# A change to a kernel

A Trainium2 kernel in Tile. Each change is traced through the code before it is run; then its result is given, and at the end why.

## The inputs

From the reference program:

~~~python
D_MODEL = 1024
BATCH = 1
SEQ = 256
DEPTH = 2
DEC_BATCH = 1
DEC_SEQ = 512
PAST_LEN = 128
HEAD_DIM = 64
N_HEADS = D_MODEL // HEAD_DIM
N_HEADS_NA = N_HEADS // 4
N_HEADS_DIL = N_HEADS - N_HEADS_NA
D_NA = N_HEADS_NA * HEAD_DIM
D_DIL = N_HEADS_DIL * HEAD_DIM
GRID_W = 64
NA_ROWS = 8
NA_COLS = 16
NA_Q_COLS = 16
NA_K_COLS = NA_Q_COLS + NA_COLS
DIL_PATTERNS = ((128, 1), (512, 4), (2048, 16))
DIL_BLOCK = 64
N_EXPERTS = 16
EXPERT_FF = D_MODEL
CAPACITY_FACTOR = 2
RMS_EPS = 1e-6
kernel_name = 'hybrid_na_dilated_ec_encoder'
_drawn_inputs = setup_inputs
def setup_inputs(seed: int = 0) -> dict:
    key = jax.random.key(seed)
    ks = jax.random.split(key, 14)
    f32 = jnp.float32
    nrm = jax.random.normal
    return {
        'x_prompt': nrm(ks[0], (BATCH, SEQ, D_MODEL), f32),
        'x_sample': nrm(ks[1], (DEC_BATCH, DEC_SEQ, D_MODEL), f32),
        'norm1': 1.0 + 0.01 * nrm(ks[2], (DEPTH, D_MODEL), f32),
        'w_in': nrm(ks[3], (DEPTH, D_MODEL, 3 * D_MODEL), f32) * D_MODEL ** -0.5,
        'rpb': 0.1 * nrm(ks[4], (DEPTH, N_HEADS_NA, 2 * NA_ROWS - 1, 2 * NA_COLS - 1), f32),
        'gain_na': 1.0 + 0.01 * nrm(ks[5], (DEPTH, D_NA), f32),
        'gain_dil': 1.0 + 0.01 * nrm(ks[6], (DEPTH, D_DIL), f32),
        'w_out': nrm(ks[7], (DEPTH, D_MODEL, D_MODEL), f32) * D_MODEL ** -0.5,
        'norm2': 1.0 + 0.01 * nrm(ks[8], (DEPTH, D_MODEL), f32),
        'w_router': nrm(ks[9], (DEPTH, D_MODEL, N_EXPERTS), f32) * D_MODEL ** -0.5,
        'w_gate': nrm(ks[10], (DEPTH, N_EXPERTS, D_MODEL, EXPERT_FF), f32) * D_MODEL ** -0.5,
        'w_up': nrm(ks[11], (DEPTH, N_EXPERTS, D_MODEL, EXPERT_FF), f32) * D_MODEL ** -0.5,
        'w_down': nrm(ks[12], (DEPTH, N_EXPERTS, EXPERT_FF, D_MODEL), f32) * EXPERT_FF ** -0.5,
        'final_norm': 1.0 + 0.01 * nrm(ks[13], (D_MODEL,), f32),
    }
def setup_inputs(seed=0):
    import zlib
    import numpy as np
    out = dict(_drawn_inputs(seed))
    spreads = {}
    factors = {'norm1': 2.983, 'gain_na': 6.731, 'gain_dil': 5.375, 'norm2': 5.581, 'final_norm': 5.495}
    for name, (base, spread) in spreads.items():
        noise = np.random.default_rng([zlib.crc32(name.encode()), seed]).standard_normal(out[name].shape)
        drawn = base * np.exp(spread * noise) if base else spread * noise
        out[name] = __import__('jax').numpy.asarray(drawn.astype(out[name].dtype))
    for name, factor in factors.items():
        out[name] = (out[name] * factor).astype(out[name].dtype)
    return out
~~~

## The kernel

This version passes the check below.

~~~python
from contextlib import ExitStack
from itertools import chain
import numpy as np
import concourse.bass as bass
import concourse.tile as tile
from concourse import mybir
F32 = mybir.dt.float32
F32R = mybir.dt.float32r
U32 = mybir.dt.uint32
AF = mybir.ActivationFunctionType
OP = mybir.AluOpType
AX = mybir.AxisListType
D = 1024
KT = D // 128
DEPTH = 2
HEADS = 16
DH = 64
NA_HEADS = 4
EXPERTS = 16
FF = 1024
EPS = 1e-6
SP, SS = 256, 512
NTOK = SS + SP
CAP_S, CAP_P = 2 * SS // EXPERTS, 2 * SP // EXPERTS
CAP = CAP_S + CAP_P
TW = 2 * SS - 128
BIG = -1.0e30
PAD = 14
UNITS = [("v", 0), ("qk", 0), ("qk", 1), ("qk", 2), ("v", 1), ("qk", 3), ("qk", 4), ("v", 2),
         ("qk", 5), ("qk", 6), ("v", 3), ("qk", 7)]
TILES = NTOK // 128
TRUNKS = ((0, SS), (SS, NTOK))
class Stream:
    def __init__(self, nc):
        self.nc = nc
        self.load, self.chunks, self.parts = [], [], {}
        self.loaded = self.split = 0
    def add(self, pool, src, parts, size, hilo, ahead):
        first = len(self.chunks)
        self.chunks += [(len(self.load), i) for i in range(parts)]
        self.load.append([pool, src, parts, size, hilo, ahead, None])
        return first
    def prefetch(self, n):
        while self.loaded < min(n, len(self.load)):
            e = self.load[self.loaded]
            e[6] = e[0]().tile([128, e[2] * e[3]], F32, name="raw")
            self.dma = self.nc.sync.dma_start(e[6], e[1])
            self.loaded += 1
    def convert(self, n):
        nc = self.nc
        while self.split < min(n, len(self.chunks)):
            g, i = self.chunks[self.split]
            self.prefetch(g + 1)
            _, _, parts, size, hilo, ahead, raw = self.load[g]
            w = raw[:, i * size:(i + 1) * size]
            hi, lo = (p.tile([128, size], F32R, name=n) for p, n in zip(hilo, ("hi", "lo")))
            nc.scalar.activation(hi, w, AF.Copy)
            nc.vector.tensor_sub(lo, w, hi.bitcast(F32))
            self.parts[self.split] = (hi, lo)
            self.split += 1
            if i == parts - 1:
                self.prefetch(g + 1 + ahead)
    def get(self, i, ahead):
        self.convert(i + 1 + ahead)
        return self.parts.pop(i)
def drain(*gens):
    for g in gens:
        for _ in g:
            pass
class Clock:
    now = 0.0
def conduct(main, sides, clock):
    due = [0.0] * len(sides)
    done = set()
    def step(i):
        d = next(sides[i], -1)
        if d == -1:
            done.add(i)
        return d
    for c in main:
        clock.now += c
        for i in range(len(sides)):
            due[i] = min(due[i] + c, 0.5)
            while due[i] > 0 and i not in done:
                d = step(i)
                if d is None or d == -1:
                    break
                due[i] -= d
    while len(done) < len(sides):
        clock.now += 0.2
        for i in range(len(sides)):
            if i not in done:
                step(i)
class Kernel:
    def __init__(self, ctx, tc, a):
        self.tc, self.nc, self.a = tc, tc.nc, a
        nc = self.nc
        self.const = ctx.enter_context(tc.tile_pool(name="const", bufs=1))
        self.dram = ctx.enter_context(tc.tile_pool(name="dram", bufs=1, space=bass.MemoryType.DRAM))
        ctx.enter_context(tc.manual_schedule())
        self.ident = self.const.tile([128, 128], F32, name="ident")
        nc.scalar.dma_start(self.ident, a["ident"])
        self.half = self.const.tile([128, 16], F32, name="half")
        nc.gpsimd.memset(self.half, -0.5)
        self.gcol = self.const.tile([128, DEPTH, KT], F32, name="gcol")
        nc.gpsimd.dma_start(self.gcol, a["gains"])
        self.wr = self.const.tile([128, DEPTH, KT, EXPERTS], F32, name="wr")
        nc.gpsimd.dma_start(self.wr, a["w_router"])
        self.xres = self.dram.tile([NTOK, D], F32, name="xres")
        self.table = self.dram.tile([NTOK, D], F32, name="table")
        self.ws = Stream(nc)
    def psum(self, tag, shape=(128, 512)):
        return self.pp.tile(list(shape), F32, name=tag, bufs=1 if tag in ("av", "o") else 2)
    def pool(self, st, name, bufs=1, side="left"):
        return st.enter_context(self.tc.tile_pool(name=name, bufs=bufs, reuse_waits="tile", side=side))
    def x_rows(self, l, t):
        return (self.a["x"] if l == 0 else self.xres)[t * 128:(t + 1) * 128]
    def rstd(self, pool, ss, n, scale):
        nc = self.nc
        v = pool.tile([128, n], F32, name="var", bufs=4)
        nc.vector.tensor_scalar(v, ss, scale, EPS, op0=OP.mult, op1=OP.add)
        r = pool.tile([128, n], F32, name="rstd", bufs=4)
        nc.gpsimd.tensor_tensor(r, v, self.half[:, :n], op=OP.pow)
        return r
    def bcast(self, pool, row, name):
        t = pool.tile([128, D], F32, name=name)
        self.nc.gpsimd.dma_start(t, bass.AP(tensor=row.tensor, offset=row.offset, ap=[[0, 128], [1, D]]))
        return t
    def norm_tile(self, pool, x, g, out):
        nc = self.nc
        ss = pool.tile([128, 1], F32, name="ss", bufs=4)
        nc.scalar.activation(out, x, AF.Square, accum_out=ss)
        r = self.rstd(pool, ss, 1, 1.0 / D)
        nc.vector.scalar_tensor_tensor(out, x, r, g, op0=OP.mult, op1=OP.mult)
    def norm1(self, l, pool, hT):
        nc = self.nc
        g = self.bcast(pool, self.a["norm1"][l:l + 1], "g1")
        xs, hs, rs = {}, {}, {}
        def load(t):
            if t < TILES:
                xs[t] = pool.tile([128, D], F32, name="x", bufs=4)
                nc.scalar.dma_start(xs[t], self.x_rows(l, t))
        def statistics(t):
            if t < TILES:
                hs[t] = pool.tile([128, D], F32, name="xn", bufs=3)
                ss = pool.tile([128, 1], F32, name="ss", bufs=4)
                nc.scalar.activation(hs[t], xs[t], AF.Square, accum_out=ss)
                rs[t] = self.rstd(pool, ss, 1, 1.0 / D)
        for t in range(4):
            load(t)
        statistics(0)
        statistics(1)
        for t in range(TILES):
            h, s = hs[t], slice(t * 128, (t + 1) * 128)
            nc.vector.scalar_tensor_tensor(h, xs[t], rs[t], g, op0=OP.mult, op1=OP.mult)
            load(t + 4)
            for b in range(2):
                p = self.psum("tp")
                for k in range(4):
                    c = (4 * b + k) * 128
                    nc.tensor.transpose(p[:, k * 128:(k + 1) * 128], h[:, c:c + 128], self.ident)
                p = p.rearrange("p (k c) -> p k c", k=4)
                ks = slice(4 * b, 4 * b + 4)
                nc.scalar.activation(hT[0][:, ks, s], p, AF.Copy)
                nc.vector.tensor_sub(hT[1][:, ks, s], p, hT[0][:, ks, s].bitcast(F32))
            statistics(t + 2)
            yield
    def x_stationary(self, p, hT, s, ws):
        nc = self.nc
        for k, (hi, lo) in enumerate(ws):
            nc.tensor.matmul(p, hT[0][:, k, s], hi, start=k == 0, stop=False)
            nc.tensor.matmul(p, hT[0][:, k, s], lo, start=False, stop=False)
            nc.tensor.matmul(p, hT[1][:, k, s], hi, start=False, stop=k == KT - 1)
            yield k
    def project(self, first, pool, hT, qk, vs, norms):
        nc = self.nc
        for n, (kind, i) in enumerate(UNITS):
            self.units = n
            c = first + 2 * n
            if kind == "qk":
                out = [pool.tile([128, NTOK], F32R, name=f"qk{j}", bufs=2) for j in range(4)]
                for a in range(2):
                    hi, lo = (w.rearrange("p (k c) -> p k c", k=KT) for w in self.ws.get(c + a, 2))
                    h, r = out[2 * a], out[2 * a + 1]
                    f = DH ** -0.5 if a == 0 else 1.0
                    for t0, t1 in TRUNKS:
                        s = slice(t0, t1)
                        p = self.psum("pj")[:, :t1 - t0]
                        for k in range(KT):
                            nc.tensor.matmul(p, hi[:, k, :], hT[0][:, k, s], start=k == 0, stop=False)
                            nc.tensor.matmul(p, hi[:, k, :], hT[1][:, k, s], start=False, stop=False)
                            nc.tensor.matmul(p, lo[:, k, :], hT[0][:, k, s], start=False, stop=k == KT - 1)
                            self.units += (t1 - t0) / NTOK / 16
                            if k < KT - 1:
                                yield (t1 - t0) / 800
                        nc.scalar.activation(h[:, s], p, AF.Copy, scale=f)
                        nc.vector.scalar_tensor_tensor(r[:, s], p, f, h[:, s].bitcast(F32),
                                                       op0=OP.mult, op1=OP.subtract)
                        if a == 1 and t1 == NTOK:
                            qk[i] = out
                        yield (t1 - t0) / 800
            else:
                ws = []
                for a in range(2):
                    hi, lo = (w.rearrange("p (k c) -> p k c", c=256) for w in self.ws.get(c + a, 1))
                    ws += [(hi[:, k, :], lo[:, k, :]) for k in range(KT // 2)]
                v = pool.tile([128, TILES, 4, 2, DH], F32R, name="v", bufs=2)
                for t in range(TILES):
                    if t == 0:
                        next(norms, None)
                    p = self.psum("pj")[:, :256]
                    for k in self.x_stationary(p, hT, slice(t * 128, (t + 1) * 128), ws):
                        if k == 1:
                            next(norms, None)
                        self.units += 1 / (KT * TILES)
                        if k < KT - 1:
                            yield 0.32
                    pv = p.rearrange("p (h d) -> p h d", h=4)
                    nc.scalar.activation(v[:, t, :, 0, :], pv, AF.Copy)
                    nc.vector.tensor_sub(v[:, t, :, 1, :], pv, v[:, t, :, 0, :].bitcast(F32))
                    if t == TILES - 1:
                        vs[i] = v
                    yield 0.32
    def mixer(self, l, pool, late, oT, pj, qk, vs, projected):
        nc = self.nc
        slots = []
        for i in range(HEADS // 2):
            slots += [(1, [2 * i, 2 * i + 1], i), (0, [2 * i], i + 0.2), (0, [2 * i + 1], i + 0.6)]
        tabs, den, e, flip, av, uT, on = {}, {}, {}, {}, {}, {}, {}
        def shape(n):
            tr, heads, y = slots[n]
            return tr, heads, len(heads), TRUNKS[tr][0], 512 // len(heads), 4 // len(heads)
        def need(kind, i):
            while (i not in qk) if kind == "qk" else (i not in vs):
                yield next(pj)
        def table(h):
            if h < HEADS and h not in tabs:
                tabs[h] = pool.tile([128, TW], F32, name="tab", bufs=3)
                nc.scalar.dma_start(tabs[h], self.a["tab_na"][l, h] if h < NA_HEADS
                                    else self.a["tab_dil"][h - NA_HEADS])
        def scores(n, i):
            tr, heads, G, t0, S, T = shape(n)
            if i == 0:
                den[n] = late.tile([128, T, G], F32, name="den", bufs=5)
            p = self.psum("s").rearrange("p (n s) -> p n s", n=G)
            x = pool.tile([128, G, S], F32, name="e", bufs=7)
            e[n, i] = x
            a, h = (0, heads[0]) if G == 1 else (i, heads[i])
            qh, ql, kh, kl = qk[h // 2]
            r = slice((h % 2) * DH, (h % 2 + 1) * DH)
            ks = slice(t0, t0 + S)
            ts = [i] if G == 1 else range(T)
            for j, t in enumerate(ts):
                s = slice(t0 + t * 128, t0 + (t + 1) * 128)
                nc.tensor.matmul(p[:, j], qh[r, s], kh[r, ks], start=True, stop=False)
                nc.tensor.matmul(p[:, j], qh[r, s], kl[r, ks], start=False, stop=False)
                nc.tensor.matmul(p[:, j], ql[r, s], kh[r, ks], start=False, stop=True)
            for j, t in enumerate(ts):
                o = SS - 128 - 128 * t
                m = pool.tile([128, 1], F32, name="m", bufs=8)
                nc.vector.tensor_tensor_reduce(out=p[:, j], in0=p[:, j], in1=tabs[h][:, o:o + S],
                                               scale=-1.0, scalar=3.0e38, op0=OP.add, op1=OP.min, accum_out=m)
                nc.scalar.activation(x[:, j], p[:, j], AF.Exp, bias=m, scale=-1.0,
                                     accum_out=den[n][:, t, a:a + 1])
        def turn(n, j):
            tr, heads, G, t0, S, T = shape(n)
            p = self.psum("tp")
            for a in range(G):
                for t in range(T):
                    w = e[n, t][:, 0] if G == 1 else e[n, a][:, t]
                    nc.tensor.transpose(p[:, a * S + t * 128:a * S + (t + 1) * 128],
                                        w[:, j * 128:(j + 1) * 128], self.ident)
            hi = pool.tile([128, 512], F32R, name="ph", bufs=2)
            lo = pool.tile([128, 512], F32R, name="pl", bufs=2)
            nc.scalar.activation(hi, p, AF.Copy)
            nc.vector.tensor_sub(lo, p, hi.bitcast(F32))
            flip[n, j] = hi, lo
        def values(n, j):
            tr, heads, G, t0, S, T = shape(n)
            if j == 0:
                av[n] = self.psum("av")
            hi, lo = flip.pop((n, j))
            for a, h in enumerate(heads):
                w = vs[h // 4][:, t0 // 128 + j, h % 4, :, :].rearrange("p a d -> p (a d)")
                s = slice(a * S, (a + 1) * S)
                nc.tensor.matmul(av[n][:, s], w, hi[:, s], start=j == 0 and a == 0, stop=False,
                                 skip_group_check=True)
                nc.tensor.matmul(av[n][:, s], w, lo[:, s], start=False, stop=j == T - 1, skip_group_check=True)
            if j == T - 1:
                ut = late.tile([DH, 512], F32, name="ut", bufs=1)
                nc.scalar.activation(ut, av[n][64:128], AF.Copy)
                for a, h in enumerate(heads):
                    if h % 2 == 0:
                        uT[tr] = late.tile([128, S], F32, name=f"uT{tr}", bufs=2 - tr)
                    s = slice(a * S, (a + 1) * S)
                    nc.vector.tensor_add(uT[tr][(h % 2) * DH:(h % 2 + 1) * DH], av[n][0:64, s], ut[:, s])
        def norm(n):
            tr, heads, G, t0, S, T = shape(n)
            p = self.psum("o")[:, :S]
            for t in range(T):
                nc.tensor.transpose(p[:, t * 128:(t + 1) * 128], uT[tr][:, t * 128:(t + 1) * 128], self.ident)
            o = late.tile([128, S], F32, name="on", bufs=1)
            nc.scalar.activation(o, p, AF.Square)
            ss = late.tile([128, 2 * T], F32, name="oss", bufs=2)
            nc.vector.tensor_reduce(ss, o.rearrange("p (g d) -> p g d", d=DH), axis=AX.X, op=OP.add)
            d2 = late.tile([128, T, 2], F32, name="od2", bufs=2)
            if G == 2:
                nc.vector.scalar_tensor_tensor(d2, den[n], EPS, den[n], op0=OP.mult, op1=OP.mult)
            else:
                for a in range(2):
                    dn = den[n - 1 + a][:, :, 0]
                    nc.vector.scalar_tensor_tensor(d2[:, :, a], dn, EPS, dn, op0=OP.mult, op1=OP.mult)
            va = late.tile([128, 2 * T], F32, name="ova", bufs=2)
            nc.vector.scalar_tensor_tensor(va, ss, 1.0 / DH, d2.rearrange("p t a -> p (t a)"),
                                           op0=OP.mult, op1=OP.add)
            r = late.tile([128, 2 * T], F32, name="or", bufs=2)
            nc.gpsimd.tensor_tensor(r, va, self.half[:, :2 * T], op=OP.pow)
            on[n] = p, r, o
        def scale(n):
            tr, heads, G, t0, S, T = shape(n)
            p, r, o = on[n]
            nc.vector.tensor_mul(o.rearrange("p (g d) -> p g d", d=DH), p.rearrange("p (g d) -> p g d", d=DH),
                                 r[:, :, None].to_broadcast([128, 2 * T, DH]))
        def back(n):
            tr, heads, G, t0, S, T = shape(n)
            i = heads[0] // 2
            o = on.pop(n)[2]
            p = self.psum("o")[:, :S]
            for t in range(T):
                nc.tensor.transpose(p[:, t * 128:(t + 1) * 128], o[:, t * 128:(t + 1) * 128], self.ident)
            nc.scalar.activation(oT[:, i, t0:t0 + S], p, AF.Copy, scale=self.gcol[:, l, i:i + 1])
        extra = []
        def fill(y, cost):
            while self.units < min(2.1 + 1.45 * y, len(UNITS) - 0.01):
                c = next(pj, None)
                if c is None:
                    break
                yield c
            if self.units > len(UNITS) - 0.01:
                if not extra:
                    yield from pj
                    extra.append(projected())
                cost *= 1.2
                while cost > 0:
                    c = next(extra[0], None)
                    if c is None:
                        break
                    cost -= c
                    yield c
        def paired(n):
            return 0 <= n < len(slots) and n % 3 != 1
        for h in range(3):
            table(h)
        N = len(slots)
        for n in range(N + 3):
            y0 = slots[n][2] if n < N else HEADS // 2
            y1 = slots[n + 1][2] if n + 1 < N else HEADS // 2
            S_, X_, A_ = [], [], []
            if n < N:
                yield from need("qk", slots[n][1][0] // 2)
                k = 2 if slots[n][0] else 4
                S_ = [(lambda i=i: scores(n, i), 0.64) for i in range(k)]
            if 0 <= n - 1 < N:
                if slots[n - 1][0] == 0:
                    table(slots[n - 1][1][0] + 3)
                yield from need("v", slots[n - 1][1][0] // 4)
                k = shape(n - 1)[5]
                X_ = [(lambda j=j: turn(n - 1, j), 0.43) for j in range(k)]
                A_ = [(lambda j=j: values(n - 1, j), 0.43) for j in range(k)]
            xa = []
            for j in range(len(X_) + 1):
                xa += X_[j:j + 1] + A_[j - 1:j] if j else X_[:1]
            B_ = [(lambda: back(n - 3), 0.3)] if paired(n - 3) else []
            N_ = [(lambda: norm(n - 2), 0.3)] if paired(n - 2) else []
            xa[1:1] = B_
            xa[3:3] = N_
            atoms = []
            m, r = len(S_), len(xa)
            done = 0
            for i in range(r + 1):
                while done < m and done * (r + 1) <= i * m:
                    atoms.append(S_[done])
                    done += 1
                if i < r:
                    atoms.append(xa[i])
            atoms += S_[done:]
            if n == N + 1:
                yield None
            if paired(n - 3):
                scale(n - 3)
            for i, (fn, c) in enumerate(atoms):
                fn()
                if n > N:
                    yield 2.0
                    continue
                yield c
                yield from fill(y0 + (y1 - y0) * (i + 1) / len(atoms), c)
    def out_split(self, pool, oT, ks, t0, t1):
        o = [pool.tile([128, len(ks), (t1 - t0) * 128], F32R, name=f"oS{len(ks)}{i}", bufs=2)
             for i in range(2)]
        src = oT[:, ks[0]:ks[-1] + 1, t0 * 128:t1 * 128]
        self.nc.scalar.activation(o[0], src, AF.Copy)
        self.nc.vector.tensor_sub(o[1], src, o[0].bitcast(F32))
        return o
    def out_load(self, l, pool, t):
        x = pool.tile([128, D], F32, name="xo", bufs=4)
        self.nc.scalar.dma_start(x, self.x_rows(l, t))
        return x
    def out_proj(self, first, o, ks, t, x):
        nc = self.nc
        s = slice(t * 128, (t + 1) * 128)
        ps = [self.psum("pj") for _ in range(2)]
        for i, k in enumerate(ks):
            if k not in self.wo:
                self.wo[k] = self.ws.get(first + k, 0)
            hi, lo = self.wo[k]
            for w, (y, a) in enumerate(((o[0], hi), (o[0], lo), (o[1], hi))):
                for b in range(2):
                    nc.tensor.matmul(ps[b], y[:, i, s], a[:, b * 512:(b + 1) * 512],
                                     start=i == 0 and w == 0, stop=i == len(ks) - 1 and w == 2)
                if i == len(ks) - 1 and w == 2:
                    for b in range(2):
                        c = slice(b * 512, (b + 1) * 512)
                        nc.vector.tensor_add(x[:, c], x[:, c], ps[b])
                yield 0.43
    def settle(self, pool, g, t, x, hs, clock):
        nc = self.nc
        nc.sync.dma_start(self.xres[t * 128:(t + 1) * 128], x)
        h = pool.tile([128, D], F32, name="h2", bufs=3)
        ss = pool.tile([128, 1], F32, name="ss", bufs=4)
        nc.scalar.activation(h, x, AF.Square, accum_out=ss)
        yield
        r = self.rstd(pool, ss, 1, 1.0 / D)
        yield
        nc.vector.scalar_tensor_tensor(h, x, r, g, op0=OP.mult, op1=OP.mult)
        nc.sync.dma_start(self.table[t * 128:(t + 1) * 128], h)
        hs[t] = h, clock.now
    def router(self, l, tr, pool, hs, route, clock):
        nc = self.nc
        t0, t1 = TRUNKS[tr]
        S, T = t1 - t0, (t1 - t0) // 128
        def wait(since, lag):
            while clock.now < since + lag:
                yield None
        lg = pool.tile([128, T, EXPERTS], F32, name=f"lg{tr}")
        for t in range(T):
            while t0 // 128 + t not in hs:
                yield None
            h, since = hs[t0 // 128 + t]
            yield from wait(since, 1.5)
            hT = pool.tile([128, KT, 128], F32, name="h2T", bufs=2)
            for b in range(2):
                p = self.psum("tp")
                for k in range(4):
                    c = (4 * b + k) * 128
                    nc.tensor.transpose(p[:, k * 128:(k + 1) * 128], h[:, c:c + 128], self.ident)
                dst = hT[:, 4 * b:4 * b + 4, :]
                src = p.rearrange("p (k c) -> p k c", k=4)
                if b:
                    nc.scalar.activation(dst, src, AF.Copy)
                else:
                    nc.vector.tensor_copy(dst, src)
                yield 0.43
            yield from wait(clock.now, 1.2)
            p = self.psum("o", (EXPERTS, 128))
            for k in range(KT):
                nc.tensor.matmul(p, self.wr[:, l, k, :], hT[:, k, :], start=k == 0, stop=k == KT - 1)
                if k == 3:
                    yield 0.85
            q = pool.tile([EXPERTS, 128], F32, name="lgT", bufs=2)
            nc.vector.tensor_copy(q, p)
            yield 0.85
            yield from wait(clock.now, 0.4)
            p = self.psum("av", (128, EXPERTS))
            nc.tensor.transpose(p, q, self.ident[:EXPERTS, :EXPERTS])
            nc.vector.tensor_copy(lg[:, t, :], p)
            yield 0.1
        mx = pool.tile([128, T], F32, name=f"rmx{tr}")
        nc.vector.tensor_reduce(mx, lg, axis=AX.X, op=OP.max)
        e = pool.tile([128, T, EXPERTS], F32, name=f"re{tr}")
        nc.vector.tensor_tensor(e, lg, mx[:, :, None].to_broadcast([128, T, EXPERTS]), op=OP.subtract)
        nc.scalar.activation(e, e, AF.Exp)
        sm = pool.tile([128, T], F32, name=f"rsm{tr}")
        nc.vector.tensor_reduce(sm, e, axis=AX.X, op=OP.add)
        nc.vector.reciprocal(sm, sm)
        nc.vector.tensor_mul(e, e, sm[:, :, None].to_broadcast([128, T, EXPERTS]))
        yield 0.1
        yield from wait(clock.now, 1.2)
        p = self.psum("tp")
        for t in range(T):
            nc.tensor.transpose(p[:EXPERTS, t * 128:(t + 1) * 128], e[:, t, :], self.ident)
        gv, iv = route
        c0, n = (0, CAP_S) if tr == 0 else (CAP_S, CAP_P)
        ix = pool.tile([EXPERTS, n], U32, name=f"ix{tr}")
        yield 0.3
        aff = pool.tile([EXPERTS, S], F32, name=f"aff{tr}")
        nc.vector.tensor_copy(aff, p[:EXPERTS, :S])
        for i in range(n // 8):
            v = gv[:, c0 + 8 * i:c0 + 8 * i + 8]
            nc.vector.max(v, aff)
            nc.vector.max_index(ix[:, 8 * i:8 * i + 8], v, aff)
            if i + 1 < n // 8:
                nc.vector.match_replace(aff, v, aff, -1.0)
            yield 1.8 if tr == 0 else 1.0
        nc.vector.tensor_scalar(iv[:, c0:c0 + n], ix, float(t0), None, op0=OP.add)
    def experts(self, l, first, pool, gT, iT, loads):
        nc = self.nc
        xT, sil, hT = {}, {}, {}
        def gather(e):
            x = pool.tile([CAP, D], F32, name="xe", bufs=2)
            nc.gpsimd.indirect_dma_start(out=x, out_offset=None, in_=self.table,
                                         in_offset=bass.IndirectOffsetOnAxis(ap=iT[:, e:e + 1], axis=0))
            return x
        def flip(x, name):
            hi = pool.tile([128, KT, CAP], F32R, name=name + "h", bufs=2 if name == "x" else 1)
            lo = pool.tile([128, KT, CAP], F32R, name=name + "l", bufs=2 if name == "x" else 1)
            for b in range(2):
                p = self.pp.tile([128, 4, CAP], F32, name="tp", bufs=2)
                for k in range(4):
                    c = (4 * b + k) * 128
                    nc.tensor.transpose(p[:, k, :], x[:, c:c + 128], self.ident[:CAP, :CAP])
                s = slice(4 * b, 4 * b + 4)
                nc.scalar.activation(hi[:, s, :], p, AF.Copy)
                nc.vector.tensor_sub(lo[:, s, :], p, hi[:, s, :].bitcast(F32))
            return hi, lo
        def product(c, x, ps):
            for i in range(4):
                hi, lo = self.ws.get(c + i, 2)
                for kk in range(2):
                    k = 2 * i + kk
                    for w, (y, a) in enumerate(((x[0], hi), (x[0], lo), (x[1], hi))):
                        for b in range(2):
                            o = kk * D + b * 512
                            nc.tensor.matmul(ps[b], y[:, k, :], a[:, o:o + 512], start=k == 0 and w == 0,
                                             stop=k == KT - 1 and w == 2)
                yield i
        def acc(tag):
            return [self.pp.tile([CAP, 512], F32, name=tag + str(b)) for b in range(2)]
        xe = {0: gather(0), 1: gather(1)}
        self.ws.prefetch(loads + 3)
        xT[0] = flip(xe.pop(0), "x")
        c = first
        ups = None
        for e in range(EXPERTS + 1):
            if e < EXPERTS:
                gp = acc("g")
                if 1 < e + 1 < EXPERTS:
                    xe[e + 1] = gather(e + 1)
                for i in product(c, xT[e], gp):
                    if i == 0 and e > 0:
                        hT[e - 1] = flip(hid, "h")
                c += 4
                sl = pool.tile([CAP, FF], F32, name="sil", bufs=1)
                for b in range(2):
                    nc.scalar.activation(sl[:, b * 512:(b + 1) * 512], gp[b], AF.Silu)
            else:
                hT[e - 1] = flip(hid, "h")
            if e > 0:
                dp = acc("d")
                for i in product(c, hT[e - 1], dp):
                    if i == 1 and e + 1 < EXPERTS:
                        xT[e + 1] = flip(xe.pop(e + 1), "x")
                c += 4
                y = pool.tile([CAP, D], F32, name="ye", bufs=2)
                for b in range(2):
                    nc.scalar.activation(y[:, b * 512:(b + 1) * 512], dp[b], AF.Copy, scale=gT[:, e - 1:e])
                nc.gpsimd.indirect_dma_start(
                    out=self.xres, out_offset=bass.IndirectOffsetOnAxis(ap=iT[:, e - 1:e], axis=0),
                    in_=y, in_offset=None, compute_op=OP.add)
            elif EXPERTS > 1:
                xT[1] = flip(xe.pop(1), "x")
            if e < EXPERTS:
                up = acc("u")
                for i in product(c, xT[e], up):
                    pass
                c += 4
                hid = pool.tile([CAP, FF], F32, name="hid", bufs=1)
                for b in range(2):
                    s = slice(b * 512, (b + 1) * 512)
                    nc.vector.tensor_mul(hid[:, s], up[b], sl[:, s])
    def layer(self, l):
        nc, tc, a = self.nc, self.tc, self.a
        with ExitStack() as lay:
            hie = []
            small = self.pool(lay, "route")
            gv = small.tile([EXPERTS, CAP], F32, name="gv")
            iv = small.tile([EXPERTS, CAP], F32, name="iv")
            gT = small.tile([CAP, EXPERTS], F32, name="gT")
            iT = small.tile([CAP, EXPERTS], U32, name="iT")
            late = self.pool(lay, "late")
            er = lay.enter_context(ExitStack())
            with ExitStack() as mx:
                self.pp = mx.enter_context(tc.tile_pool(name="ps", bufs=2, space=bass.MemoryType.PSUM,
                                                        reuse_waits="tile"))
                rs = mx.enter_context(ExitStack())
                oT = self.pool(rs, "oT", 1, "right").tile([128, KT, NTOK], F32, name="oT")
                raw = self.pool(rs, "rawm", 3, "right")
                hilo = self.pool(rs, "hilom", 3, "right")
                sh, so = (rs.enter_context(ExitStack()) for _ in range(2))
                sa = mx.enter_context(ExitStack())
                f = [self.ws.add(lambda: raw, a["w_in"][l, i], 1, 1024, (hilo, hilo), 2) for i in range(2 * len(UNITS))]
                self.ws.prefetch(len(self.ws.load) - 2 * len(UNITS) + 3)
                self.ws.convert(f[0] + 2)
                hp = self.pool(sh, "hT", 1, "right")
                hT = [hp.tile([128, KT, NTOK], F32R, name=f"hT{i}") for i in range(2)]
                qk, vs = {}, {}
                heads = self.pool(sa, "heads", 2)
                with ExitStack() as s:
                    pj = self.project(f[0], heads, hT, qk, vs, self.norm1(l, self.pool(s, "nrm"), hT))
                    while 0 not in vs:
                        next(pj)
                fo = len(self.ws.chunks)
                self.wo, xs, hs, xp, op = {}, {}, {}, [], []
                A, B = range(6), range(6, KT)
                def projected():
                    sh.close()
                    hi2 = self.pool(so, "hiloo", 3, "right")
                    for k in range(6):
                        self.ws.add(lambda: raw, a["w_out"][l, k], 1, 1024, (hilo, hilo) if k < 3 else (hi2, hi2), 2)
                    xp.append(self.pool(so, "xo", 1, "right"))
                    op.append(self.pool(so, "oS", 1, "right"))
                    return head[0]
                def early(ts):
                    o = self.out_split(op[0], oT, A, ts[0], ts[0] + 1)
                    for t, u in zip(ts, ts[1:] + [None]):
                        xs[t] = self.out_load(l, xp[0], t)
                        for i, c in enumerate(self.out_proj(fo, o, A, 0, xs[t])):
                            if i == 8 and u is not None:
                                nxt = self.out_split(op[0], oT, A, u, u + 1)
                            yield c
                        if u is not None:
                            o = nxt
                head = [early([4, 5, 0, 1])]
                rest = self.mixer(l, self.pool(sa, "att", 2), late, oT, pj, qk, vs, projected)
                for c in rest:
                    if c is None:
                        break
                sa.close()
                rawe = [self.pool(er, "rawe0")]
                with ExitStack() as s:
                    rt = self.pool(s, "rt")
                    g = self.bcast(rt, a["norm2"][l:l + 1], "g2")
                    hi3 = self.pool(rs, "hilor", 2, "right")
                    for k in range(6, KT):
                        self.ws.add(lambda: raw, a["w_out"][l, k], 1, 1024, (hi3, hi3), 1)
                    ne = len(self.ws.load)
                    fe = self.expert_loads(l, rawe, hie)
                    clock = Clock()
                    waits = []
                    def go():
                        for w in waits:
                            next(w, None)
                    def final(t, steps=0):
                        o = self.out_split(rt, oT, B, t, t + 1)
                        yield from self.out_proj(fo, o, B, 0, xs[t])
                        go()
                        w = self.settle(rt, g, t, xs[t], hs, clock)
                        next(w)
                        waits.append(w)
                    def out():
                        yield from head[0]
                        yield from final(4)
                        yield from final(5)
                        for i, c in enumerate(early([2, 3])):
                            if i in (3, 6):
                                go()
                            yield c
                        drain(rest)
                        for t in range(4):
                            yield from final(t)
                        for _ in range(2):
                            yield 1.0
                            go()
                        rs.close()
                        rawe.extend(self.pool(er, f"rawe{i}", 1, "right") for i in (1, 2))
                        hie.extend(self.pool(er, n, 3, "right") for n in ("hie", "loe"))
                        self.ws.prefetch(ne + 2)
                    sides = [rest] + [self.router(l, tr, rt, hs, (gv, iv), clock) for tr in range(2)]
                    conduct(out(), sides, clock)
                p = self.psum("tp")
                nc.tensor.transpose(p[:CAP, 0:EXPERTS], gv, self.ident[:EXPERTS, :EXPERTS])
                nc.tensor.transpose(p[:CAP, EXPERTS:2 * EXPERTS], iv, self.ident[:EXPERTS, :EXPERTS])
                nc.vector.tensor_copy(gT, p[:CAP, 0:EXPERTS])
                nc.vector.tensor_copy(iT, p[:CAP, EXPERTS:2 * EXPERTS])
            with ExitStack() as ex:
                self.pp = ex.enter_context(tc.tile_pool(name="pe", bufs=1, space=bass.MemoryType.PSUM,
                                                        reuse_waits="tile"))
                self.ws.convert(fe + 2)
                self.experts(l, fe, self.pool(ex, "act"), gT, iT, ne)
    def expert_loads(self, l, raw, hilo):
        order = [("w_gate", 0), ("w_up", 0)]
        for e in range(1, EXPERTS):
            order += [("w_gate", e), ("w_down", e - 1), ("w_up", e)]
        order.append(("w_down", EXPERTS - 1))
        return [self.ws.add(lambda i=i: raw[i % 3], self.a[n][l, e], 4, 2048, hilo, 2)
                for i, (n, e) in enumerate(order)][0]
    def final(self):
        nc, tc = self.nc, self.tc
        with tc.tile_pool(name="fin", bufs=2, reuse_waits="tile") as pool:
            g = self.bcast(pool, self.a["final_norm"], "gf")
            for t in range(NTOK // 128):
                x = pool.tile([128, D], F32, name="x", bufs=3)
                nc.sync.dma_start(x, self.xres[t * 128:(t + 1) * 128])
                h = pool.tile([128, D], F32, name="xn", bufs=3)
                self.norm_tile(pool, x, g, h)
                o = self.a["y_sample"][t * 128:(t + 1) * 128] if t < SS // 128 else \
                    self.a["y_prompt"][t * 128 - SS:(t + 1) * 128 - SS]
                nc.scalar.dma_start(o, h)
def build(tc, aps):
    with ExitStack() as ctx:
        k = Kernel(ctx, tc, aps)
        for l in range(DEPTH):
            k.layer(l)
        k.final()
def alibi_slopes(n):
    import math
    def pow2(m):
        start = 2.0 ** (-8.0 / m)
        return [start ** (i + 1) for i in range(m)]
    if math.log2(n).is_integer():
        s = pow2(n)
    else:
        c = 2 ** int(math.floor(math.log2(n)))
        s = pow2(c) + pow2(2 * c)[0::2][:n - c]
    return np.asarray(s, dtype=np.float32)
def dilated_table():
    d = np.abs(np.arange(128)[:, None] - np.arange(TW)[None, :] + (SS - 128))
    c = (d <= 64).astype(np.int32) + ((d % 4 == 0) & (d <= 256)) + ((d % 16 == 0) & (d <= 1024))
    log = np.where(c > 0, np.log(np.maximum(c, 1)), 0.0).astype(np.float32)
    s = alibi_slopes(HEADS - NA_HEADS)
    b = -s[:, None, None] * d.astype(np.float32)[None] + log[None]
    return np.where(c[None] > 0, b, np.float32(BIG)).astype(np.float32)
def na_table(rpb):
    p, j = np.arange(128)[:, None], np.arange(TW)[None, :] - (SS - 128)
    ro = j // 64 - p // 64
    qc, kc = p % 64, j % 64
    w0 = np.clip(qc - 8, 0, 48)
    ok = (kc >= w0) & (kc < w0 + 16)
    t = rpb[:, :, np.clip(ro + 7, 0, 14), np.clip(kc - qc + 15, 0, 30)]
    out = np.full(t.shape, BIG, np.float32)
    out[:, :, ok] = t[:, :, ok]
    return out
def layout(i):
    A = {k: np.asarray(v) for k, v in i.items()}
    w = A["w_in"].reshape(DEPTH, KT, 128, 3 * D)
    units = np.empty((DEPTH, 2 * len(UNITS), 128, 1024), np.float32)
    for n, (kind, u) in enumerate(UNITS):
        for h in range(2):
            if kind == "v":
                b = w[:, 4 * h:4 * h + 4, :, 2 * D + 256 * u:2 * D + 256 * (u + 1)]
            else:
                b = w[:, :, :, h * D + 128 * u:h * D + 128 * (u + 1)]
            units[:, 2 * n + h] = b.transpose(0, 2, 1, 3).reshape(DEPTH, 128, 1024)
    wo = A["w_out"].reshape(DEPTH, KT, 128, D)
    out = {
        "x": np.concatenate([A["x_sample"].reshape(SS, D), A["x_prompt"].reshape(SP, D)]),
        "w_in": units, "w_out": wo,
        "tab_na": na_table(A["rpb"]), "tab_dil": dilated_table(),
        "ident": np.eye(128, dtype=np.float32),
        "norm1": A["norm1"], "norm2": A["norm2"], "final_norm": A["final_norm"].reshape(1, D),
        "gains": np.concatenate([A["gain_na"], A["gain_dil"]], 1).reshape(DEPTH, KT, 128).transpose(2, 0, 1),
        "w_router": A["w_router"].reshape(DEPTH, KT, 128, EXPERTS).transpose(2, 0, 1, 3),
    }
    for n in ("w_gate", "w_up", "w_down"):
        out[n] = A[n].reshape(DEPTH, EXPERTS, KT, 128, D).transpose(0, 1, 3, 2, 4).reshape(
            DEPTH, EXPERTS, 128, KT * D)
    return {k: np.ascontiguousarray(v) for k, v in out.items()}
def kernel(**inputs):
    import concourse.bacc as bacc
    from concourse.bass_utils import run_bass_kernel_spmd
    arrays = layout(inputs)
    nc = bacc.Bacc("TRN2", target_bir_lowering=False, num_devices=1)
    aps = {}
    for n, v in arrays.items():
        aps[n] = nc.dram_tensor(f"in_{n}", v.shape, mybir.dt.from_np(v.dtype), kind="ExternalInput").ap()
    aps["y_prompt"] = nc.dram_tensor("y_prompt", (SP, D), F32, kind="ExternalOutput").ap()
    aps["y_sample"] = nc.dram_tensor("y_sample", (SS, D), F32, kind="ExternalOutput").ap()
    with tile.TileContext(nc) as tc:
        build(tc, aps)
    r = run_bass_kernel_spmd(nc, [{f"in_{n}": v for n, v in arrays.items()}], core_ids=[0])
    y = r.results[0]
    return y["y_prompt"].reshape(1, SP, D), y["y_sample"].reshape(1, SS, D)
~~~

## The check

Each version is built for the chip and then run in the instruction-level simulator with its race detector on. The run must end, and the outputs must be finite and agree with the reference within bounds. A version can fail by a data race, a semaphore race, a deadlock, NaN or inf, wrong values, a read of memory that it has not written, or a refusal by the build. The simulator fills memory that was never written with NaN and refuses most reads of bytes that still belong to an earlier tile. Tile gives a tile its slot at its first write; tiles of one tag take their slots in the order in which the code first writes them, while other ready work may be reordered; a deadlock over slots is found when the kernel is built. The race detector takes semaphore waits and drains, with what follows from them, as order. Queue order serves between TensorE's matmuls and transposes, except in the row-tile case below; on another engine it does not order a compute instruction's write after an earlier compute instruction's read, whatever the distance. It also counts as data races, when nothing orders them, two engines on one PSUM bank and 32-partition quadrant, reads included; two matmuls from different row tiles of one tiling mode into one bank and quadrant; and two Pool instructions in which different Q7 cores both read or both write the same 16 partitions, the cores being counted from each operand's start partition. A wait on an engine's compute instruction covers its earlier compute instructions. Most reads of SBUF or PSUM bytes last written under another tensor's name are refused, padding included.

## Change 1, to the kernel above

~~~diff
--- before.py
+++ after.py
@@ -25,7 +25,7 @@
 CAP = CAP_S + CAP_P
 TW = 2 * SS - 128
 BIG = -1.0e30
-PAD = 14
+SPREAD = 0.75
 UNITS = [("v", 0), ("qk", 0), ("qk", 1), ("qk", 2), ("v", 1), ("qk", 3), ("qk", 4), ("v", 2),
          ("qk", 5), ("qk", 6), ("v", 3), ("qk", 7)]
 TILES = NTOK // 128
@@ -146,23 +146,28 @@
                 ss = pool.tile([128, 1], F32, name="ss", bufs=4)
                 nc.scalar.activation(hs[t], xs[t], AF.Square, accum_out=ss)
                 rs[t] = self.rstd(pool, ss, 1, 1.0 / D)
+        def normalize(t):
+            if t < TILES:
+                nc.vector.scalar_tensor_tensor(hs[t], xs[t], rs[t], g, op0=OP.mult, op1=OP.mult)
+                load(t + 4)
+        def turn(t, b):
+            p = self.psum("tp")
+            for k in range(4):
+                c = (4 * b + k) * 128
+                nc.tensor.transpose(p[:, k * 128:(k + 1) * 128], hs[t][:, c:c + 128], self.ident)
+            p = p.rearrange("p (k c) -> p k c", k=4)
+            ks, s = slice(4 * b, 4 * b + 4), slice(t * 128, (t + 1) * 128)
+            nc.scalar.activation(hT[0][:, ks, s], p, AF.Copy)
+            nc.vector.tensor_sub(hT[1][:, ks, s], p, hT[0][:, ks, s].bitcast(F32))
         for t in range(4):
             load(t)
         statistics(0)
         statistics(1)
+        normalize(0)
         for t in range(TILES):
-            h, s = hs[t], slice(t * 128, (t + 1) * 128)
-            nc.vector.scalar_tensor_tensor(h, xs[t], rs[t], g, op0=OP.mult, op1=OP.mult)
-            load(t + 4)
-            for b in range(2):
-                p = self.psum("tp")
-                for k in range(4):
-                    c = (4 * b + k) * 128
-                    nc.tensor.transpose(p[:, k * 128:(k + 1) * 128], h[:, c:c + 128], self.ident)
-                p = p.rearrange("p (k c) -> p k c", k=4)
-                ks = slice(4 * b, 4 * b + 4)
-                nc.scalar.activation(hT[0][:, ks, s], p, AF.Copy)
-                nc.vector.tensor_sub(hT[1][:, ks, s], p, hT[0][:, ks, s].bitcast(F32))
+            turn(t, 0)
+            normalize(t + 1)
+            turn(t, 1)
             statistics(t + 2)
             yield
     def x_stationary(self, p, hT, s, ws):
@@ -180,7 +185,7 @@
             if kind == "qk":
                 out = [pool.tile([128, NTOK], F32R, name=f"qk{j}", bufs=2) for j in range(4)]
                 for a in range(2):
-                    hi, lo = (w.rearrange("p (k c) -> p k c", k=KT) for w in self.ws.get(c + a, 2))
+                    hi, lo = (w.rearrange("p (k c) -> p k c", k=KT) for w in self.ws.get(c + a, 0))
                     h, r = out[2 * a], out[2 * a + 1]
                     f = DH ** -0.5 if a == 0 else 1.0
                     for t0, t1 in TRUNKS:
@@ -191,6 +196,8 @@
                             nc.tensor.matmul(p, hi[:, k, :], hT[1][:, k, s], start=False, stop=False)
                             nc.tensor.matmul(p, lo[:, k, :], hT[0][:, k, s], start=False, stop=k == KT - 1)
                             self.units += (t1 - t0) / NTOK / 16
+                            if t0 == 0 and k in (2, 5):
+                                self.ws.convert(min(c + a + 2 + k // 5, first + 2 * len(UNITS)))
                             if k < KT - 1:
                                 yield (t1 - t0) / 800
                         nc.scalar.activation(h[:, s], p, AF.Copy, scale=f)
@@ -202,12 +209,14 @@
             else:
                 ws = []
                 for a in range(2):
-                    hi, lo = (w.rearrange("p (k c) -> p k c", c=256) for w in self.ws.get(c + a, 1))
+                    hi, lo = (w.rearrange("p (k c) -> p k c", c=256) for w in self.ws.get(c + a, 0))
                     ws += [(hi[:, k, :], lo[:, k, :]) for k in range(KT // 2)]
                 v = pool.tile([128, TILES, 4, 2, DH], F32R, name="v", bufs=2)
                 for t in range(TILES):
                     if t == 0:
                         next(norms, None)
+                    if t == 2:
+                        self.ws.convert(c + 3)
                     p = self.psum("pj")[:, :256]
                     for k in self.x_stationary(p, hT, slice(t * 128, (t + 1) * 128), ws):
                         if k == 1:
@@ -378,7 +387,7 @@
             m, r = len(S_), len(xa)
             done = 0
             for i in range(r + 1):
-                while done < m and done * (r + 1) <= i * m:
+                while done < m and done * (r + 1) * SPREAD <= i * m:
                     atoms.append(S_[done])
                     done += 1
                 if i < r:
~~~

### Trace

1. Hunks in order.
- H1: unused `PAD` removed, `SPREAD = 0.75` added.
- H2: `norm1` split into `normalize(t)` and `turn(t, b)`. `normalize(t + 1)`, with `load(t + 5)`, moves between the two turns of tile t. Tags x (bufs 4), xn (3), ss, var, rstd (4), PSUM tp (2), hT.
- H3: qk `ws.get(c + a, 2)` becomes ahead 0. Tags hi, lo in `hilom` (bufs 3), raw in `rawm` (bufs 3).
- H4: `ws.convert(min(c + a + 2 + k // 5, first + 24))` at t0 == 0, k = 2 and 5.
- H5: v `ws.get(c + a, 1)` becomes ahead 0.
- H6: `ws.convert(c + 3)` at t == 2 of a v unit.
- H7: score atoms are issued earlier among the `xa` atoms. Tags s (2), e (7), m (8), den (5), tp, av, o.

2. H1. `PAD` appears nowhere else in the file. `SPREAD` is a Python float used only in a comparison.

3. H2, x slots. Loads 0..3 fill four slots. `normalize(0)` reads x0 last, then writes x4 into its slot. In trip 0, `normalize(1)` reads x1 last and `load(5)` follows. `load(6)` and later are cut by `t < TILES`. The load DMA sits on the ScalarE queue and waits for the earlier-issued `scalar_tensor_tensor`. That instruction needs rs[1], which comes from `statistics(1)`, issued before it. No cycle forms.

4. H2, are inputs ready? `normalize(t + 1)` needs rs[t+1] and hs[t+1]. For t = 0 they come from the prologue. For t = 1, `statistics(2)` ran at the end of trip 0. For t = 4, `statistics(5)` ran at the end of trip 3. For t = 5 the guard skips. `turn(t, ·)` reads hs[t] after `normalize(t)` from trip t−1. Each tile is normalised exactly once.

5. H2, xn slots (3). `statistics(t + 2)` allocates hs[t+2] in the slot of hs[t−1], whose last readers are the transposes of `turn(t − 1, 1)`, already issued. rstd and ss have at most three live of four. The yield stays at the end of each trip, so hT columns of tile t are written before `x_stationary` for tile t. The first `next(norms)` comes at t == 0, then one at k == 1 per tile. The VectorE `normalize` touches only SBUF, so it adds no PSUM access between the two `tensor_sub` calls.

6. H3 and H4, meaning of convert. `convert(n)` splits chunks below n. `get(i, 0)` calls `convert(i + 1)`, so chunk i always exists before `parts.pop(i)`. Take the old version with chunk i = c + a: chunks up to i+2 are converted at the get. New version: k = 2 gives n = i + 2 (chunk i+1), and k = 5 gives n = i + 3 (chunk i+2). The live chunks are i, i+1 and i+2, which is three slots.

7. Does hi of chunk i+2 take a free slot? It takes the slot of chunk i−1. For a = 1, chunk i−1 is the a = 0 weights, whose matmuls over both trunks were all issued before. For a = 0 it belongs to the previous unit, also fully issued. Those matmuls depend only on hT, on earlier pj evacuations and on earlier conversions, all issued ahead on ScalarE and VectorE. The wait resolves.

8. Run from the start, layer 0, first = 0. `layer` converts 0 and 1. Unit 0 (v) gets 0 and 1, and at t == 2 `convert(3)` makes chunk 2 in the third slot, which is empty. Unit 1 (qk, c = 2), a = 0: k = 2 makes chunk 3 in slot 0, k = 5 makes chunk 4 in slot 1. Both slots held the v weights, now finished. a = 1 (i = 3): k = 2 asks n = 5, already done, and k = 5 makes chunk 5 in the slot of chunk 2.

9. Middle: unit 3 (c = 6), a = 1 (i = 7) makes chunk 9. Unit 4 (v, c = 8) holds 8 and 9, and at t == 2 makes chunk 10 in the slot of chunk 7, whose readers are done. A v unit holds two chunks throughout, so one extra is the limit, and `c + 3` gives exactly one. Unit 10 (v, c = 20) makes 22.

10. Last: unit 11 (c = 22). a = 0, k = 5 asks min(25, 24) = 24 and makes 23. a = 1 is clamped at 24. Could w_out chunks be registered by then? `projected()` runs only after `yield from pj`, so they could not, and the clamp keeps them out anyway. In layer 1 `first` is f[0], so the bound shifts with it.

11. Raw slots. Converting chunk g prefetches up to load g+2 (`g + 1 + ahead`, ahead 2), into the slot of raw g−1, which is already converted. The order of prefetches is unchanged, only their position moves. Unit 0's chunk-2 conversion now falls while `nrm` is open, and it uses only `hilom` and `rawm`, which are opened earlier. No new space is taken.

12. Conversions inside an open pj accumulation group touch SBUF only. The group's PSUM tile has no reader until its evacuation.

13. H7, order within a slot. Score i issues before xa[i'] once done·(r+1)·0.75 ≤ i'·m.
- n%3 = 0: m = 2, xa has 8 atoms plus B and no N (n−2 ≡ 1). B needs paired(n−3), true, so r = 9. S0 comes at 0 and S1 when 7.5 ≤ 2i, at i = 4 (formerly 5).
- n%3 = 1: m = 4, xa has 4 atoms, B is unpaired, N is paired, so r = 5. Thresholds 4.5·d ≤ 4i give i = 2, 3, 4 (formerly 2, 3, 5).
- n%3 = 2: m = 4, r = 10. 8.25·d ≤ 4i gives i = 3, 5, 7 (formerly 3, 6, 9).

14. e slots (7) are the real question. For G = 1, every `turn(n − 1, j)` reads all four e tiles of slot n−1, so they stay live until the last turn. Count allocations per cycle: 2, 4, 4.
- n%3 = 0: 4 old + 2 new = 6, which fits.
- n%3 = 1: 2 old + 4 new = 6, which fits.
- n%3 = 2: 4 old + 4 new = 8. The fourth score must follow `turn(n − 1, 3)`.

15. The list for n%3 = 2. The base is X0, X1, A0, X2, A1, X3, A2, A3. `xa[1:1] = B_` gives X0, B, X1, A0, and so on. `xa[3:3] = N_` gives X0, B, X1, N, A0, X2, A1, X3, A2, A3. Check the guards at n = 5: paired(2) is true and paired(3) is true, so r = 10 and X3 has index 7. S3 is appended at i = 7 before `xa[7]`: 3·11·0.75 = 24.75 ≤ 28. At i = 6, 24.75 > 24. So S3 precedes X3 for n = 5. At n = 2, paired(−1) is false, so r = 9 and X3 has index 6. There 22.5 ≤ 24 at i = 6, so S3 again precedes X3. The old rule gave 30 ≤ 32 at i = 8, after X3.

16. Follow n = 2. The live e tiles are e[1, 0..3] and e[2, 0..2], which is seven. The Exp for e[2, 3] on ScalarE needs the slot of e[1, 0], released only after the transposes of `turn(1, 3)`, which come later in the code. Can those transposes run first? On TensorE they follow the S3 matmuls, which need an s buffer freed by the Exp of S1, already issued. They need a tp buffer. The two tp buffers alternate, and the one needed was evacuated by an earlier ScalarE copy and VectorE sub. None of this passes through the blocked Exp.

17. Is any `fill` work in between blocked? After S3, `fill` issues pj matmuls ahead of X3 on TensorE. A new pj tile needs an earlier evacuation: two buffers, so TensorE stalls behind the blocked Exp only if two evacuations fall between S3 and X3. One atom advances y by about 0.4/13, about 0.045 units. A qk unit step is 0.042 or 0.021, so a few steps at most and at most one evacuation. A conversion there needs chunk i+1 or i+2, not the weights in use. A get at a new chunk finds it converted earlier. From the end of the projection, `early` work fills about 0.77 cost, two `out_proj` steps. Where one of these steps needs an `out_split` or a `ws.get` conversion on ScalarE, it is queued behind the blocked Exp, and TensorE then waits ahead of X3. Units reach 12 at y ≈ 6.8, so n = 20 (y 6.6 to 7) may meet this; n = 23 surely runs `early`. How `manual_schedule` treats a write whose slot's release comes later in the code is not printed.

18. Weighing. H2 to H6 close on slot counts. H7 makes an eighth e tile first written before the last reader of the first, from n = 2 on. Under a manual, in-order schedule the allocation finds no released slot at that point in the order. Free reordering would let X3 go ahead and pass. The forecast is a slot deadlock found at build, at `scores(2, 3)` or at a later n%3 = 2 slot.

Verdict before the run: it deadlocks (chance of passing: 35 in 100).

### Result

The version deadlocked.

~~~text
DeadlockException: Deadlock detected!
Tile raw_3817 (needed by I-3818, InstDMACopy from kernel.py::47) is waiting for a slot of tag 'raw' (without tag= or offset=, a tile's tag is its name) of pool 'rawm' (bufs=3); all of that tag's slots are held by raw_3749, raw_3770, raw_3792.
Tile e_3781 (needed by I-3787, InstActivation from kernel.py::272) is waiting for a slot of tag 'e' (without tag= or offset=, a tile's tag is its name) of pool 'att' (bufs=7); all of that tag's slots are held by e_3478, e_3516, e_3547, e_3589, e_3622, e_3669, e_3711.
If the tiles on a line above must be live at the same time, raise bufs= for their tag or give some of them another tag.
  line 787, in kernel: with tile.TileContext(nc) as tc:
~~~

## Trying a fix

Steps 15 and 16 found it: `e_3781`, needed by `I-3787` at tag `e` (bufs=7), matches the eighth tile before the last `turn`. Raw tile `raw_3817` likely waits behind that Exp. The last score must follow that turn; an eighth buffer would cost tight SBUF.

~~~diff
--- before.py
+++ after.py
@@ -388,5 +388,6 @@
             done = 0
             for i in range(r + 1):
-                while done < m and done * (r + 1) * SPREAD <= i * m:
+                while (done < m and done * (r + 1) * SPREAD <= i * m
+                       and (len(X_) + done < 7 or X_[-1] in atoms)):
                     atoms.append(S_[done])
                     done += 1
~~~

`len(X_)` equals the older slot's `e` tiles, 2 or 4, so only the fourth score of an n%3 = 2 slot is held, until `turn(n - 1, 3)` is listed. At n = 2 it lands at i = 7, at n = 5 at i = 8. All other early positions stay, and no space is added. The remaining risk is a second fault in the moved conversions, whose three slots close by the count; passing is likely. Chance of passing: 88 in 100.

The patched version passed the check.

The pass confirms that holding the fourth score behind the last turn cures the fault; the patched version was not run on a chip. It gives up only that score's earliest place.

## Why change 1 failed

In a `G == 1` slot each turn reads all four `e` tiles, so when n%3 = 2 the fourth new score needs a slot that only the last turn's transposes free. The old rule placed that score later, at n = 2 by 30 ≤ 4i, thus i = 8; `SPREAD` alone removed this. The cycle likely closes through `fill`: its ScalarE work, queued behind the blocked Exp, holds TensorE ahead of those transposes.

On a chip. The build stops while the instructions are being ordered, so no program exists and nothing reaches a chip.

The trace in hindsight. Steps 14 and 15 found the eighth `e` tile ahead of the last turn, and step 17 likely what closed the cycle. Step 10's "a = 0, k = 5 asks min(25, 24) = 24 and makes 23" is false: k = 2 already asks 22 + 2 = 24 and makes chunk 23, so k = 5 finds it done; the clamp and the slot count are unaffected. Step 11's "now falls while `nrm` is open" is no change: the old `ws.get(c + a, 1)` at a = 1 converted chunk 2 with `nrm` open too. Steps 16 to 18 rested on unprinted `manual_schedule` behaviour, and the result settles only that the turn did not pass in one such slot.

The close spacing of the raw tiles fits the `w_out` conversions that `out_proj` makes at each k, so that slot is likely n = 20 of layer 0. In that case slots n = 2 to 17 went through as step 16 allowed, step 17's `ws.get` conversion closed the cycle, and step 18's "the allocation finds no released slot at that point in the order" is not by itself the deadlock. The patched version keeps H2 to H6 and passes, which supports the slot counts of steps 3 to 12, the raw count in step 11 included.

To carry over. When a change issues producers earlier in an interleaved schedule, recount the peak live tiles of each tag against `bufs` at the worst phase, placing each new first write against the last reader of the oldest tile. A first write listed ahead of that reader deadlocks only if the reader, or work queued ahead of it on its engine, waits in turn on the blocked instruction or on work queued behind it.
